# A change to a kernel

A Trainium2 kernel in Tile. Each change is traced through the code before it is run; then its result is given, and at the end why.

## The inputs

From the reference program:

~~~python
D_MODEL = 1024
BATCH = 1
SEQ = 128
DEPTH = 2
DEC_BATCH = 1
DEC_SEQ = 512
PAST_LEN = 128
GRID_W = 64
D_MIX = D_MODEL
MIX_W = D_MIX // 4
CHUNK = 128
EPS = 1e-6
SSD_HEAD_DIM = 64
SSD_HEADS = MIX_W // SSD_HEAD_DIM
SSD_GROUPS = 2
SSD_STATE = 64
SSD_CONV = 4
SSD_XBC = MIX_W + 2 * SSD_GROUPS * SSD_STATE
SSD_COLS = MIX_W + SSD_XBC + 2 * SSD_HEADS
RET_HEADS = 4
RET_HEAD_DIM = MIX_W // RET_HEADS
ROPE_BASE = 10000.0
RET_COLS = 4 * MIX_W
S5_GROUP_CH = 16
S5_GROUPS = MIX_W // S5_GROUP_CH
S5_STATE = 64
S5_COLS = MIX_W
LRU_BLOCKS = 4
LRU_BLOCK = MIX_W // LRU_BLOCKS
LRU_CONV = 4
LRU_C = 8.0
LRU_COLS = 2 * MIX_W
IN_COLS = SSD_COLS + RET_COLS + S5_COLS + LRU_COLS
D_FF = ((8 * D_MODEL // 3 + 127) // 128) * 128
FFN_CONV = 3
kernel_name = 'hybrid_diffusion_parallel_ssm_step'
_first_inputs = setup_inputs
_narrow_inputs = setup_inputs
~~~

The reference program's inputs, by name, type and shape:

~~~text
x_prompt: float32 [1, 128, 1024]
x_sample: float32 [1, 512, 1024]
state_ssd: float32 [1, 2, 2, 4, 64, 64]
state_ret: float32 [1, 2, 2, 4, 64, 64]
state_s5: float32 [1, 2, 2, 16, 64, 2]
state_lru: float32 [1, 2, 2, 256]
c: float32 [1, 1024]
c_ctx: float32 [1024]
norm1_w: float32 [2, 1024]
norm2_w: float32 [2, 1024]
mod_w: float32 [2, 1024, 6144]
mod_b: float32 [2, 6144]
w_in: float32 [2, 1024, 2568]
ssd_conv_w: float32 [2, 4, 512]
ssd_conv_b: float32 [2, 512]
ssd_dt_bias: float32 [2, 2, 4]
ssd_a_log: float32 [2, 2, 4]
ssd_d: float32 [2, 4]
ssd_norm_w: float32 [2, 256]
ret_gn_w: float32 [2, 256]
s5_lam_re: float32 [2, 2, 16, 64]
s5_lam_im: float32 [2, 2, 16, 64]
s5_log_step: float32 [2, 2, 16]
s5_b_re: float32 [2, 16, 64, 16]
s5_b_im: float32 [2, 16, 64, 16]
s5_c_re: float32 [2, 16, 16, 64]
s5_c_im: float32 [2, 16, 16, 64]
s5_d: float32 [2, 256]
s5_glu_w: float32 [2, 256, 512]
lru_conv_w: float32 [2, 4, 256]
lru_conv_b: float32 [2, 256]
lru_wa: float32 [2, 2, 4, 64, 64]
lru_ba: float32 [2, 2, 4, 64]
lru_wx: float32 [2, 2, 4, 64, 64]
lru_bx: float32 [2, 2, 4, 64]
lru_lambda: float32 [2, 2, 256]
w_out: float32 [2, 1024, 1024]
ffn_w_up: float32 [2, 1024, 5632]
ffn_conv_w: float32 [2, 3, 2816]
ffn_conv_b: float32 [2, 2816]
ffn_w_down: float32 [2, 2816, 1024]
final_norm_w: float32 [1024]
~~~

## The kernel

This version passes the check below. Parts that the changes do not touch are left out, as marked.

~~~python
from contextlib import ExitStack
import numpy as np
import concourse.bass as bass
import concourse.tile as tile
from concourse import mybir
from concourse._compat import with_exitstack
F32 = mybir.dt.float32
F32R = mybir.dt.float32r
I32 = mybir.dt.int32
AF = mybir.ActivationFunctionType
ALU = mybir.AluOpType
PSUM = bass.MemoryType.PSUM
DRAM = bass.MemoryType.DRAM
P = 128
NT = 640
PGW = 648
PGB = 656
P0, S0 = 2, 133
EPS = 1e-6
L = 2
HALF = ((0, 320), (320, 320))
HO = (1, 0)
SEG = (((0, 128, P0), (128, 192, S0)), ((0, 320, S0 + 192),))
CSEG = (((0, 128, 1), (128, 192, 0)), ((0, 320, 0),))
GRP = (6, 6, 6, 4)
NF = 22
TB = 81
SK = 2
PB = "b"
EXTRA = ''
TBA = 1
PCP = 1
TSC = 1
TSZ = 1
TSR = 1
LB = 1
FPS = 2
MR = 'C'
ORDER = ("s5 gb lru lru gb ssd ssd z lru ssd z ret ret ssd ret ssd ret ret ret ret",
         "s5 ssd gb lru ssd lru gb z lru ssd z ret ssd ret ret ssd ret ret ret ret")
RAWS = 5
SPLITS = 5
_PAR = [
    ("norm1", 8), ("norm2", 8), ("mod_b", 48), ("scw", 16), ("scb", 4), ("dtb", 8), ("alog", 8),
    ("sd", 2), ("snw", 2), ("gnw", 2), ("lre", 16), ("lim", 16), ("lst", 16), ("s5i", 32),
    ("lcw", 8), ("lcb", 2), ("lba", 4), ("lbx", 4), ("lam", 4), ("lri", 4), ("fcw", 66), ("fcb", 22),
]
PAR = {}
_o = 0
for _n, _w in _PAR:
    PAR[_n] = (_o, _w)
    _o += _w
NPAR = _o
_CST = [
    ("idn", 128), ("ones", 128), ("triU", 128), ("triL", 128), ("cen", 128), ("j64", 128),
    ("rdec", 512), ("rrow", 512), ("rtail", 8), ("rcd", 4),
]
CST = {}
_o = 0
for _n, _w in _CST:
    CST[_n] = (_o, _w)
    _o += _w
NCST = _o
@with_exitstack
def hybrid_kernel(ctx: ExitStack, tc: tile.TileContext, I, O, dbg=None):
    nc = tc.nc
    fresh, last = {}, {}
    hold = [None, None]
    sec = ["start"]
    class Eng:
        def __init__(self, e):
            self.e = e
        def __getattr__(self, name):
            f = getattr(self.e, name)
            def call(*a, **k):
                r = f(*a, **k)
                if dbg is not None and hasattr(r, "ins"):
                    dbg[r.ins.name] = sec[0]
                out = a[0] if a else k.get("out", k.get("out_ap"))
                tag = fresh.pop(out.tensor.name, None)
                ins = r.ins
                order = mybir.DependencyInfo(mybir.DependencyClass.NoSync, mybir.DependencyReason.SCHED_ONLY)
                if tag is not None:
                    if tag in last:
                        tc.add_manual_dep(ins, last[tag], order, reason="tiles in order")
                    last[tag] = ins.name
                if hold[0] is not None:
                    tc.add_manual_dep(ins, hold[0], order, reason="after")
# ... lines 89 to 91 left out
    V, G, A, T, SP = Eng(nc.vector), Eng(nc.gpsimd), Eng(nc.scalar), Eng(nc.tensor), Eng(nc.sync)
    def pool(name, bufs=1, **kw):
        return ctx.enter_context(tc.tile_pool(name=name, bufs=bufs, **kw))
# ... lines 95 to 100 left out
    PAGES = {"A": 12, "B": 12, "C": 12, "Ya": 2, "Yb": 2, "Yc": 2, "Yd": 2, "H": 16}
    if EXTRA:
        PAGES[EXTRA] += 1
    BANKS = {"mm": 3, "a": 1, "b": 2, "c": 1, "mod": 1}
    def page(tag, dt=F32, name="pg"):
        t = pgp.tile([P, PGB if tag == "B" else PGW], dt, tag=tag, name=name, bufs=PAGES[tag])
        fresh[t.tensor.name] = tag
        return t
    def paged(tag, shape, name, dt=F32):
        n = int(np.prod(shape))
        t = page(tag, dt, name)[:, :n]
        if len(shape) == 1:
            return t
        names = "abcd"[:len(shape)]
        return t.rearrange(f"p ({' '.join(names)}) -> p {' '.join(names)}", **dict(zip(names[1:], shape[1:])))
    def bank(tag):
        t = psp.tile([P, 512], F32, tag=tag, name=tag, bufs=BANKS[tag])
        fresh[t.tensor.name] = tag
        return t
    def r2f(ap):
        return ap.bitcast(F32)
    ct = cst.tile([P, NCST], F32, name="ct")
    ret0 = CST["rdec"][0]
    def load_consts(part):
        w = slice(0, ret0) if part == 0 else slice(ret0, NCST)
        SP.dma_start(ct[:, w], I["cst"][:, w])
    def C(name):
        o, w = CST[name]
        return ct[:, o:o + w]
    glob = cst.tile([P, 24], F32, name="glob")
    SP.dma_start(glob, I["glob"])
    par = [cst.tile([P, NPAR], F32, name=f"par{l}") for l in range(L)]
    SP.dma_start(par[0], I["par"][0])
    c_eps = cst.tile([P, 1], F32, name="c_eps")
    V.memset(c_eps, EPS)
    c_tiny = cst.tile([P, 1], F32, name="c_tiny")
    V.memset(c_tiny, 1e-30)
    idn = C("idn")
    def pr(l, name, i=0, n=None):
        o, w = PAR[name]
        return par[l][:, o + i:o + (w if n is None else i + n)]
    x = [None] * 8
    xd = [drm.tile([8, P, NT], F32, name=f"xd{l}") for l in range(L)]
    def load_x(l):
        for k in range(8):
            x[k] = page("B", name="x")[:, :NT]
            SP.dma_start(x[k], I["x"][k] if l == 0 else xd[l][k])
    lo_eng = [G, V]
    lo_i = [0]
    def wsplit(ap, n, cut=512, le=None, tag=None):
        out = []
        for c0 in range(0, n, cut):
            w = min(cut, n - c0)
            raw = wp.tile([P, 512], F32, tag="raw", name="raw", bufs=RAWS)
            SP.dma_start(raw[:, :w], ap[:, c0:c0 + w])
            if tag:
                hi, lo = page(tag, F32R, "whi")[:, :512], page(tag, F32R, "wlo")[:, :512]
            else:
                hi = wp.tile([P, 512], F32R, tag="hi", name="hi", bufs=SPLITS)
                lo = wp.tile([P, 512], F32R, tag="lo", name="lo", bufs=SPLITS)
            A.copy(hi[:, :w], raw[:, :w])
            lo_i[0] += 1
            (le or lo_eng[lo_i[0] % len(lo_eng)]).tensor_tensor(lo[:, :w], raw[:, :w], r2f(hi[:, :w]), op=ALU.subtract)
            out.append((c0, c0 + w, hi, lo))
        return out
    def split(src, hi, lo, eng=None):
        A.copy(hi, src)
        (eng or G).tensor_tensor(lo, src, r2f(hi), op=ALU.subtract)
    def mm3(ps, wh, wl, mh, ml, first, last):
        T.matmul(ps, wh, mh, start=first, stop=False)
        T.matmul(ps, wh, ml, start=False, stop=False)
        T.matmul(ps, wl, mh, start=False, stop=last)
    def col_tile(w, act, nk=8, width=128, halves=(0, 1), col=None, ks=None, out=None):
        col = col or (lambda k: k * width)
        some = ks or range(nk)
        old = sec[0]
        sec[0] = old + "*"
        out = [out] if out is not None else [bank("mm") for _ in halves]
        for c0, c1, hi, lo in w:
            ks = [k for k in some if c0 <= col(k) < c1]
            for ps, h in zip(out, halves):
                o, n = HALF[h]
                for k in ks:
                    c = slice(col(k) - c0, col(k) - c0 + width)
                    mm3(ps[:width, :n], hi[:, c], lo[:, c], act[k][0][:, o:o + n], act[k][1][:, o:o + n],
                        k == 0, k == nk - 1)
        sec[0] = old
        return out
    def first_tiles(units, act, steps=None):
        ws = [wsplit(u, 1024, le=G) for u in units]
        out = [[None, None] for _ in ws]
        for ks in steps or ():
            for h in HO:
                for i, (w, o) in enumerate(zip(ws, out)):
                    if o[h] is None:
                        o[h] = bank("a" if i and h == HO[1] else "mm")
                    col_tile(w, act, halves=(h,), ks=ks, out=o[h])
        if steps:
# ... lines 199 to 203 left out
    s4 = cst.tile([P, 8, 32], F32, name="s4")
    G.memset(s4, 0.0)
    A.activation(s4[:, :, 0:2], glob[:, 8:24].rearrange("p (k c) -> p k c", c=2), AF.Silu)
    mod0 = cst.tile([P, 2, 8, 2], F32, name="mod0")
    modT = [[mod0[:, c] if l == 0 and c < 2 else cst.tile([P, 8, 2], F32, name=f"mod{l}_{c}") for c in range(6)]
            for l in range(L)]
    def mod_turn(ps):
        rows = smp.tile([P, 512], F32, tag="modtt", name="modtt")[:, 0:256]
        A.copy(rows, ps[:, 0:256])
        for i in range(2):
            T.transpose(ps[:, 256 + 128 * i:384 + 128 * i], rows[:, 128 * i:128 * i + 128], idn)
        return ps[:, 256:512]
    def mod_first(q):
        ps = bank("mod")
# ... lines 218 to 226 left out
        src = mod_turn(ps).rearrange("p (k j r) -> p j k r", k=2, j=4)[:, :, :, 0:2]
        ks = slice(2 * q, 2 * q + 2)
        V.tensor_tensor(mod0[:, :, ks], src[:, 0:2],
                        pr(0, "mod_b", 0, 16).rearrange("p (c k) -> p c k", c=2)[:, :, ks].unsqueeze(3).to_broadcast(
# ... lines 231 to 233 left out
    def mod_units(l, c, pages):
        ps = bank("mod")
        after = mybir.DependencyInfo(mybir.DependencyClass.Sync, mybir.DependencyReason.DATA)
        n = 2 if pages == "B" else 1
        for k0 in range(0, 8, n):
            raws = [page(pages, name="mraw")[:, :512] for _ in range(2 * n)]
            dmas = [SP.dma_start(raws[i], I["mod_w"][l, c, k0 + i // 2, :, 512 * (i % 2):512 * (i % 2) + 512])
                    for i in range(2 * n)]
            for j in range(4 * n):
                k, b = k0 + j // 4, j % 4
                mm = T.matmul(ps[32 * b:32 * b + 32, 0:256], s4[:, k, :], raws[j // 2][:, 256 * (j % 2):256 * (j % 2) + 256],
                              start=k == 0, stop=k == 7, tile_position=(0, 32 * b))
                if j // 2 < 2 * n - 1:
                    tc.add_manual_dep(mm.ins, dmas[-1].ins.name, after, reason="all at a time")
            if k < 7:
                yield
        src = mod_turn(ps).rearrange("p (i j r) -> p j i r", i=2, j=4)[:, :, :, 0:2]
        V.tensor_tensor(modT[l][c].rearrange("p (j i) r -> p j i r", i=2), src,
                        pr(l, "mod_b", c * 8, 8).rearrange("p (j i) -> p j i", i=2).unsqueeze(3).to_broadcast([P, 4, 2, 2]),
                        op=ALU.add)
        yield
    fill = []
    def mod_queue(l, chunks, pages):
        for c in chunks:
            fill.append(mod_units(l, c, pages))
    fcount = [0]
    def filler(n=1, skip=False):
        if skip:
            fcount[0] += 1
            if fcount[0] % SK:
                return
        old = sec[0]
        sec[0] = "mod"
        while n and fill:
            try:
                next(fill[0])
                n -= 1
            except StopIteration:
                fill.pop(0)
        sec[0] = old
    def drain():
        while fill:
            filler()
    amul = [[cst.tile([P, 8, 2], F32, name=f"am{l}_{i}") for i in range(2)] for l in range(L)]
    def mod_scale(l, i, ks=slice(0, 8)):
        nw = pr(l, "norm1" if i == 0 else "norm2")[:, ks]
        am = amul[l][i][:, ks]
        V.scalar_tensor_tensor(am, modT[l][1 + 3 * i][:, ks], 1.0,
                               nw.unsqueeze(2).to_broadcast([P, ks.stop - ks.start, 2]), op0=ALU.add, op1=ALU.mult)
        V.tensor_scalar(am, am, -0.5, None, op0=ALU.mult)
    def rsqrt_of(ms, q, p, out):
        A.activation(q, ms, AF.Abs_reciprocal_sqrt, bias=c_eps)
        V.scalar_tensor_tensor(p, ms, EPS, q, op0=ALU.add, op1=ALU.mult)
        V.tensor_tensor(p, p, q, op=ALU.mult)
        V.scalar_tensor_tensor(out, p, -3.0, q, op0=ALU.add, op1=ALU.mult)
    class Norm:
        def __init__(self):
            self.acc = page("Ya", name="nacc")
            self.rs = page("Ya", name="nrs")
        def add(self, k, h, tag="mod", tail=False):
            o, n = HALF[h]
            acc = self.acc[:, o:o + n]
# ... lines 296 to 300 left out
            if k < 7 or h == HO[0]:
                (G if k in (1, 3, 5) and not tail else V).tensor_tensor(acc, acc, sq, op=ALU.add)
            if k < 7:
                return
            ps = bank(tag)[:, :n]
            T.matmul(ps, C("ones"), acc, start=True, stop=h == HO[0])
            if h == HO[1]:
                T.matmul(ps, C("ones"), sq, start=False, stop=True)
            rsqrt_of(ps, acc, sq, self.rs[:, o:o + n])
        def first(self):
            pss = [bank("b")[:, :HALF[h][1]] for h in HO]
            for k in range(8):
                for ps, h in zip(pss, HO):
                    o, n = HALF[h]
                    sq = page("Yb", name="nsq")[:, :n]
                    A.activation(sq, x[k][:, o:o + n], AF.Square, scale=1.0 / 32.0)
                    T.matmul(ps, C("ones"), sq, start=k == 0, stop=k == 7)
            for ps, h in zip(pss, HO):
                o, n = HALF[h]
                rsqrt_of(ps, self.acc[:, o:o + n], page("Yb", name="nsq")[:, :n], self.rs[:, o:o + n])
        def apply(self, l, i, h, hh, ks=range(8)):
            am, sh = amul[l][i], modT[l][3 * i]
            o, n = HALF[h]
            for k in ks:
                t = page("Yc" if k % 4 < 2 else "Yd", name="nt")
                hi, lo = [v[:, o:o + n] for v in hh[k]]
                for a, w, c in CSEG[h]:
                    w = slice(a, a + w)
                    V.scalar_tensor_tensor(t[:, w], x[k][:, o:o + n][:, w], am[:, k, c:c + 1], self.rs[:, o:o + n][:, w],
                                           op0=ALU.mult, op1=ALU.mult)
                for a, w, c in CSEG[h]:
                    w = slice(a, a + w)
                    A.activation(hi[:, w], t[:, w], AF.Identity, bias=sh[:, k, c:c + 1])
                for a, w, c in CSEG[h]:
                    w = slice(a, a + w)
                    if k % 2:
                        A.activation(t[:, w], t[:, w], AF.Identity, bias=sh[:, k, c:c + 1])
                    else:
                        V.scalar_tensor_tensor(lo[:, w], t[:, w], sh[:, k, c:c + 1], r2f(hi[:, w]),
                                               op0=ALU.add, op1=ALU.subtract)
                if k % 2:
                    G.tensor_tensor(lo, t[:, :n], r2f(hi), op=ALU.subtract)
    def h_pages():
        return [(page("H", F32R, "hhi"), page("H", F32R, "hlo")) for _ in range(8)]
    def residual(m, h, ps, gate):
        o, n = HALF[h]
        for a, w, c in CSEG[h]:
            xs = x[m][:, o + a:o + a + w]
            V.scalar_tensor_tensor(xs, ps[:, a:a + w], gate[:, m, c:c + 1], xs, op0=ALU.mult, op1=ALU.add)
    def zero_pads(pg):
        G.memset(pg[:, 0:2], 0.0)
        G.memset(pg[:, 130:133], 0.0)
        G.memset(pg[:, 645:648], 0.0)
    EVP = 400
    def evac(pss, pg, rows=P):
        with tc.high_priority(EVP):
            for h in range(2):
                o, n = HALF[h]
                A.copy(pg[:rows, o:o + n], pss[h][:rows, :n])
    def evac_padded(pss, pg):
        zero_pads(pg)
        with tc.high_priority(EVP):
            for h in range(2):
                for a, w, d in SEG[h]:
                    A.copy(pg[:, d:d + w], pss[h][:, a:a + w])
    def conv(src, dst, w, b, left, ntap, act=True):
        n = 643
        for i in range(ntap):
            s = src[:, 2 + i - left:2 + i - left + n]
            d = dst[:, 2:2 + n]
            if i == 0 and act:
                A.activation(d, s, AF.Identity, scale=w[:, i:i + 1], bias=b)
            elif i == 0:
                V.tensor_scalar(d, s, w[:, i:i + 1], b, op0=ALU.mult, op1=ALU.add)
            else:
                V.scalar_tensor_tensor(d, s, w[:, i:i + 1], d, op0=ALU.mult, op1=ALU.add)
    cnt = {}
    def sm(shape, dt=F32):
        n = int(np.prod(shape))
        w, k = (16, 22) if n <= 16 else (32, 10) if n == 32 else (40, 12)
        cnt[w] = cnt.get(w, 0) + 1
        t = smp.tile([P, n], dt, tag=f"s{w}_{cnt[w] % k}", name="s")
        return t if len(shape) == 1 else t.rearrange("p (a b) -> p a b", b=shape[1])
    def s_tt(a, b, op, out=None):
        out = sm(a.shape[1:]) if out is None else out
        V.tensor_tensor(out, a, b, op=op)
        return out
    def s_ts(a, s0, op0, s1=None, op1=None, out=None, dt=F32):
        out = sm(a.shape[1:], dt) if out is None else out
        if op1 is None:
            V.tensor_scalar(out, a, s0, None, op0=op0)
        else:
            V.tensor_scalar(out, a, s0, s1, op0=op0, op1=op1)
        return out
    def s_stt(a, s, b, op0, op1, out=None):
        out = sm(a.shape[1:]) if out is None else out
        V.scalar_tensor_tensor(out, a, s, b, op0=op0, op1=op1)
        return out
    M_, A_, S_ = ALU.mult, ALU.add, ALU.subtract
    MAGIC = 12582912.0
    def s_exp(xin, out=None):
        xc = s_ts(xin, 88.0, ALU.min, -87.0, ALU.max)
        k = s_ts(xc, 1.4426950408889634, M_, MAGIC, A_)
        s_ts(k, MAGIC, S_, out=k)
        r = s_stt(k, -0.693359375, xc, M_, A_, out=xc)
        s_stt(k, 2.12194440e-4, r, M_, A_, out=r)
        p = s_ts(r, 1.0 / 5040.0, M_)
        for c in (1.0 / 720, 1.0 / 120, 1.0 / 24, 1.0 / 6, 0.5, 1.0):
            p = s_stt(p, c, r, A_, M_, out=p)
        p = s_ts(p, 1.0, A_, out=p)
        e = s_ts(k, 127.0, A_, 8388608.0, M_, dt=I32)
        return s_tt(p, e.bitcast(F32), M_, out=out)
    def s_log1p(t, out=None):
        d = s_ts(t, 2.0, A_)
        V.reciprocal(d, d)
        s = s_tt(t, d, M_, out=d)
        s2 = s_tt(s, s, M_)
        p = s_ts(s2, 1.0 / 17, M_)
        for c in (1.0 / 15, 1.0 / 13, 1.0 / 11, 1.0 / 9, 1.0 / 7, 1.0 / 5, 1.0 / 3):
            p = s_stt(p, c, s2, A_, M_, out=p)
        p = s_stt(p, 1.0, s, A_, M_, out=p)
        return s_ts(p, 2.0, M_, out=out)
    def s_softplus(xin, sign=1.0, out=None):
        y = s_ts(xin, sign, M_)
        na = s_stt(y, -1.0, y, M_, ALU.min)
        e = s_exp(na, out=na)
        lg = s_log1p(e)
        return s_stt(y, 0.0, lg, ALU.max, A_, out=out)
    def s_cis(th, out):
# ... lines 430 to 449 left out
        g1 = s_ts(m, 0.5, ALU.is_ge)
# ... lines 451 to 453 left out
        s_tt(g1, g3, S_, out=sg[:, 0])
# ... lines 455 to 459 left out
        return s_tt(cs, sg, M_, out=out)
    def p_cmul(a, b, out, conj=False):
        t, u = sm([2, 16]), sm([2, 16])
        s_tt(a[:, 0:1].to_broadcast([P, 2, 16]), b, M_, out=t)
        s_tt(a[:, 1:2].to_broadcast([P, 2, 16]), b[:, ::-1], M_, out=u)
        s_tt(t[:, 0], u[:, 0], A_ if conj else S_, out=out[:, 0])
        if conj:
            s_tt(u[:, 1], t[:, 1], S_, out=out[:, 1])
        else:
            s_tt(t[:, 1], u[:, 1], A_, out=out[:, 1])
        return out
    def p_sq(a, out):
        t = s_tt(a, a, M_)
        s_stt(a[:, 0], 2.0, a[:, 1], M_, M_, out=out[:, 1])
        s_tt(t[:, 0], t[:, 1], S_, out=out[:, 0])
        return out
    s5d = []
    for l in range(L):
        s5d.append((drm.tile([8, P, 512], F32, name=f"wb{l}"), drm.tile([8, P, 512], F32, name=f"wc{l}"),
                    drm.tile([8, P, PGB], F32, name=f"tb{l}"), drm.tile([16, 16, 15, 16], F32, name=f"zz{l}")))
    s5x0 = [cst.tile([P, 16, 2, 2], F32, name=f"s5x0_{l}") for l in range(L)]
    s5ph = [cst.tile([P, 2, 16], F32, name=f"s5ph_{l}") for l in range(L)]
    DH = (slice(0, 64), slice(64, 128))
    def s5_prep(l):
        wb, wc, tb, zz = s5d[l]
        p1, p2, p3, pc = ("C", "C", "C", "C") if l else ("A", "B", "B", "Yc")
        def keep(name, shape):
            return smp.tile([P] + shape, F32, tag=f"k_{name}", name=name)
        def cmul(a, b, out, tmp, conj=False):
            for i in range(2):
                V.tensor_tensor(out[i], a[i], b[0], op=M_)
                V.tensor_tensor(tmp[i], a[1 - i], b[1], op=M_)
                V.tensor_tensor(out[i], out[i], tmp[i], op=S_ if (i == 1) == conj else A_)
# ... lines 493 to 608 left out
            def wide(t):
                return t[:, o:o + 4].unsqueeze(2).to_broadcast([P, 4, 8, 16])
            def pwr(t):
                return t[:, o:o + 4, :].unsqueeze(3).to_broadcast([P, 4, 8, 16])
            def big(tag):
                return paged(p3, [4, 8, 16], tag)
# ... lines 615 to 657 left out
    def s5_mixer(l, hh, y, steps):
        u = []
        yield
        tiles = first_tiles([I["w_in"][l, 4 + i] for i in range(2)], hh, steps)
# ... lines 662 to 686 left out
        fin = smp.tile([P, 2, 16], F32, tag="s5fin", name="s5fin")
        yt = []
        W = 4 * TB
        def block(t, g):
            z = zz[:, g]
            SP.dma_start(t, bass.AP(tensor=z.tensor, offset=z.offset, ap=[[16, 8], [3840, 16], [1, 128]]))
# ... lines 693 to 701 left out
            def gi(t):
                return t.rearrange("p (g i c) -> p g i c", g=2, i=2)
# ... lines 704 to 771 left out
        st = smp.tile([P, 2, 16], F32, tag="s5st", name="s5st")
# ... lines 773 to 793 left out
    def lru_mixer(l, hh, y):
# ... lines 795 to 797 left out
        kk = smp.tile([P, 4], F32, tag="lkk", name="lkk")
        s_softplus(pr(l, "lam"), -1.0, out=kk)
        V.tensor_scalar(kk, kk, 2.0, None, op0=M_)
        k2 = smp.tile([P, 4], F32, tag="lk2", name="lk2")
        V.tensor_scalar(k2, kk, -2.0, None, op0=M_)
        hb = smp.tile([P, 8], F32, tag="lhb", name="lhb")
        V.tensor_scalar(hb[:, 0:4], pr(l, "lba"), 0.5, None, op0=M_)
        V.tensor_scalar(hb[:, 4:8], pr(l, "lbx"), 0.5, None, op0=M_)
        st = smp.tile([P, 2, 2], F32, tag="lst", name="lst")
        n = 644
        hs = []
        for i in range(2):
            yield
            pss = col_tile(wsplit(I["w_in"][l, i], 1024), hh)
            raw = page("A", name="lraw")
            evac_padded(pss, raw)
# ... lines 814 to 817 left out
            for d in range(2):
                o = 2 * d + i
                gt = []
                for ax in range(2):
                    t = page("A", name="lg")
                    for h in range(2):
                        ps = bank("mod" if l and h else "a")
                        T.matmul(ps[:, 0:322], gw[d][:, ax, i, :], xr[:, 2 + 322 * h:324 + 322 * h], start=True, stop=True)
                        A.activation(t[:, 2 + 322 * h:324 + 322 * h], ps[:, 0:322], AF.Tanh, scale=0.5,
                                     bias=hb[:, 4 * ax + o:4 * ax + o + 1])
                    gt.append(t)
                th = page("A", name="lT")[:, 2:2 + n]
                tr = gt[0][:, 2:2 + n]
                A.activation(th, tr, AF.Tanh, scale=kk[:, o:o + 1], bias=kk[:, o:o + 1])
                A.activation(tr, tr, AF.Exp, scale=k2[:, o:o + 1], bias=k2[:, o:o + 1])
                ds.append((th, tr, gt[1]))
            if LB:
                hold[0] = hold[1]
# ... lines 836 to 859 left out
        SP.dma_start(O["st_lru"][l], st)
        yield
        for i in range(2):
            for a, w, s in ((0, 128, P0), (128, 512, S0)):
                G.tensor_tensor(y[i][:, a:a + w], y[i][:, a:a + w], hs[i][:, s:s + w], op=M_)
    def gates(l, hh, units, out, func):
        for i in range(2):
            yield
            pss = col_tile(wsplit(I["w_in"][l, units[i]], 1024), hh)
            for h in range(2):
                o, w = HALF[h]
                if func is None:
                    A.activation(out[i][:, o:o + w], pss[h][:, :w], AF.Tanh, scale=0.5)
                    V.scalar_tensor_tensor(out[i][:, o:o + w], out[i][:, o:o + w], 1.0, pss[h][:, :w], op0=A_, op1=M_)
                else:
                    A.activation(out[i][:, o:o + w], pss[h][:, :w], func)
        yield
    def chunk_cols(k):
        return P0 if k == 0 else S0 + 128 * (k - 1)
    def tokens(src, cols, tag, put):
        for k0, n in ((0, 1), (1, 4)):
            ps = bank(tag)
            for k in range(n):
                c = cols(k0 + k)
                T.transpose(ps[:, 128 * k:128 * k + 128], src[:, c:c + 128], idn)
            put(ps[:, 0:128 * n].rearrange("p (k c) -> p k c", c=128), k0, n)
    def enter_states(tag, btag, src, t, lhs, rhs, cd, out):
        S = [paged(tag, [4, 128], "S") for _ in range(2)]
# ... lines 888 to 890 left out
        for d in range(2):
            ps = bank(btag)
            for j in range(4):
                k = 0 if j == 0 else j if d == 0 else 5 - j
                T.matmul(ps[:, 128 * j:128 * j + 128], lhs[:, k], rhs[d][:, k], start=True, stop=True)
            blk = [slice(64 * g, 64 * g + 64) for g in range(2)]
            for j in range(3):
                ck = j if d == 0 else 3 - j
# ... lines 899 to 902 left out
            for b in blk:
                A.copy(out[b, d], ps[b, b])
        return S
    cumd = [drm.tile([40, P], F32, name=f"cumd{l}") for l in range(L)]
    def ssd_mixer(l, hh, y):
        dr = smp.tile([P, 8, 8], F32, tag="dtraw", name="dtraw")
        SP.dma_start(dr, I["w_dt"][l].rearrange("p (k c) -> p k c", c=8))
        dw = smp.tile([P, 8, 16], F32R, tag="dtw", name="dtw")
        V.tensor_copy(dw[:, :, 0:8], dr)
        V.tensor_tensor(dw[:, :, 8:16], dr, r2f(dw[:, :, 0:8]), op=S_)
        yield
        if TSC:
            V.tensor_scalar(pr(l, "scw", 0, 20), pr(l, "scw", 0, 20), 0.5, None, op0=M_)
        dtc = page("C", name="dtc")
        old = sec[0]
        sec[0] = old + "*"
        for o, n in HALF:
            ps = bank("mm")
            for k in range(8):
                for j in range(2):
                    T.matmul(ps[:16, :n], dw[:, k], hh[k][j][:, o:o + n], start=k + j == 0, stop=k + j == 8)
            A.copy(dtc[0:16, o:o + n], ps[:16, :n])
        sec[0] = old
        ps = bank("c")
        for t in range(5):
# ... lines 928 to 932 left out
        dt = smp.tile([P, 40], F32, tag="dt", name="dt")
# ... lines 934 to 936 left out
        la = smp.tile([P, 5, 8], F32, tag="la", name="la")
        V.tensor_tensor(la, dt3, na.unsqueeze(1).to_broadcast([P, 5, 8]), op=M_)
        V.tensor_scalar(la, la, -1.0, None, op0=M_)
        ps = bank("c")
# ... lines 941 to 943 left out
        cum = smp.tile([P, 5, 8], F32, tag="cum", name="cum")
# ... lines 945 to 947 left out
        ncum = smp.tile([P, 5, 4], F32, tag="ncum", name="ncum")
# ... lines 949 to 952 left out
        ps = bank("c")
        T.transpose(ps[0:40, 0:128], cr_.rearrange("p a b -> p (a b)"), idn)
        A.copy(dtc[0:40, 0:128], ps[0:40, 0:128])
        SP.dma_start(cumd[l], dtc[0:40, 0:128])
        V.tensor_tensor(tl, pv[:, 2], cum, op=S_)
# ... lines 958 to 960 left out
        cd = smp.tile([P, 5, 2, 2], F32, tag="scd", name="scd")
# ... lines 962 to 964 left out
        tw = smp.tile([P, 2, 2, 5, 2], F32, tag="tw", name="tw")
# ... lines 966 to 968 left out
        def conv_tile(u, i):
            pss = col_tile(wsplit(I["w_in"][l, u], 1024), hh)
            rw = page("C", name="sraw")
            evac_padded(pss, rw)
            xc = page("C", name="sxc")
            conv(rw, xc, pr(l, "scw", 4 * i, 4), pr(l, "scb", i, 1), 2, 4)
            if TSC:
                A.activation(rw[:, 2:645], xc[:, 2:645], AF.Tanh)
                V.scalar_tensor_tensor(xc[:, 2:645], rw[:, 2:645], 1.0, xc[:, 2:645], op0=A_, op1=M_)
            else:
                A.activation(xc[:, 2:645], xc[:, 2:645], AF.Silu)
            return xc
        yield
        bt = conv_tile(6, 2)
        yield
        cr = conv_tile(7, 3)
        gp = [paged("C", [5, 128], "sG") for _ in range(2)]
        for g in range(2):
            rows = slice(64 * g, 64 * g + 64)
            for k0, n in ((0, 4), (4, 1)):
                ps = bank("c")
                for k in range(n):
                    c0 = chunk_cols(k0 + k)
                    T.matmul(ps[:, 128 * k:128 * k + 128], bt[rows, c0:c0 + 128], cr[rows, c0:c0 + 128], start=True,
                             stop=True)
                A.copy(gp[g][:, k0:k0 + n], ps[:, 0:128 * n].rearrange("p (k c) -> p k c", c=128))
        btok = paged("C", [5, 128], "btok")
        tokens(bt, chunk_cols, "c", lambda ps, k0, n: A.copy(btok[:, k0:k0 + n], ps))
        so = smp.tile([P, 2, 2, 64], F32, tag="sso", name="sso")
        for t in range(2):
            yield
            xt = conv_tile(8 + 2 * t, t)
            xk = paged("C", [5, 128], "xk")
            tokens(xt, chunk_cols, "c", lambda ps, k0, n: A.copy(xk[:, k0:k0 + n], ps))
            xs = [paged("C", [5, 128], "sxs") for _ in range(2)]
            for d in range(2):
                G.tensor_tensor(xs[d].rearrange("p k (g c) -> p k g c", g=2), xk.rearrange("p k (g c) -> p k g c", g=2),
                                tw[:, d, t].unsqueeze(3).to_broadcast([P, 5, 2, 64]), op=M_)
            S = enter_states("C", "c", I["st_ssd"][l], t, btok, xs, lambda d, k: cd[:, k, d, t:t + 1], so[:, :, t])
            gtag = "a" if t else "c"
            for k in range(5):
                c0 = chunk_cols(k)
                cb = page("C", name="scb")
                r = 8 * k + 4 * t
# ... lines 1013 to 1015 left out
                for g in range(2):
                    h = 2 * g + t
                    hs = slice(128 * g, 128 * g + 128)
                    A.activation(e[:, hs], cb[:, hs], AF.Identity, bias=ncum[:, k, h:h + 1])
                    V.scalar_tensor_tensor(e[:, hs], cb[:, 256 + 128 * g:384 + 128 * g], cum[:, k, 4 + h:5 + h], e[:, hs],
                                           op0=S_, op1=ALU.min)
                    A.activation(dm[:, hs], C("triL"), AF.Copy, scale=dt3[:, k, 4 + h:5 + h])
                    V.scalar_tensor_tensor(dm[:, hs], C("triU"), dt3[:, k, h:h + 1], dm[:, hs], op0=M_, op1=A_)
                A.activation(e, e, AF.Exp)
                if k:
                    ce = cb[:, 0:512].rearrange("p (d c) -> p d c", d=2)[:, :, 0:128]
                    for g in range(2):
                        rows = slice(64 * g, 64 * g + 64)
                        A.activation(ce[rows], cb[rows, 0:512].rearrange("p (d g c) -> p d g c", d=2, g=2)[:, :, g, :], AF.Exp)
                    V.tensor_tensor(ce, ce, cr[:, c0:c0 + 128].unsqueeze(1).to_broadcast([P, 2, 128]), op=M_)
                G.tensor_tensor(e, e, dm, op=M_)
                for g in range(2):
                    hs = slice(128 * g, 128 * g + 128)
                    V.tensor_tensor(dm[:, hs], e[:, hs], gp[g][:, k], op=M_)
                out = bank(gtag)[:, 0:128]
                for g in range(2):
                    w = slice(64 * g, 64 * g + 64)
                    T.matmul(out[w], xk[:, k, w], dm[:, 128 * g:128 * g + 128], start=True, stop=k == 0,
                             tile_position=(0, 64 * g))
                if k:
                    for d in range(2):
                        T.matmul(out, S[d][:, k - 1], ce[:, d], start=False, stop=d == 1)
                V.scalar_tensor_tensor(xt[:, c0:c0 + 128], xt[:, c0:c0 + 128], pr(l, "sd", t, 1), out, op0=M_, op1=A_)
            for a, w, s in ((0, 128, P0), (128, 512, S0)):
                V.tensor_tensor(y[t][:, a:a + w], y[t][:, a:a + w], xt[:, s:s + w], op=M_)
        SP.dma_start(O["st_ssd"][l], so)
        nw = smp.tile([P, 2], F32, tag="snw", name="snw")
# ... lines 1048 to 1062 left out
    def ret_mixer(l, hh, y):
# ... lines 1064 to 1067 left out
        so = smp.tile([P, 2, 2, 64], F32, tag="rso", name="rso")
        cosp, sinp = page("A", name="rcos"), page("A", name="rsin")
        SP.dma_start(cosp[:, :512], I["rot"][0])
        SP.dma_start(sinp[:, :512], I["rot"][1])
        def rotated(u):
            pss = col_tile(wsplit(I["w_in"][l, u], 1024), hh)
            q = page("A", name="rq")
            evac(pss, q)
            sw = page("A", name="rsw")
            V.stream_shuffle(sw[:, :512], q[:, 128:640], swap)
            V.tensor_tensor(sw[:, :512], sw[:, :512], sinp[:, :512], op=M_)
            G.tensor_tensor(q[:, 128:640], q[:, 128:640], cosp[:, :512], op=M_)
            V.tensor_tensor(q[:, 128:640], q[:, 128:640], sw[:, :512], op=A_)
            return q
        def attend(t, q, kx):
            ktok = paged("A", [5, 128], "ktok")
            tokens(kx, lambda k: 128 * k, "b", lambda ps, k0, n: A.copy(ktok[:, k0:k0 + n], ps))
            vs = [paged("A", [5, 128], "rvs") for _ in range(2)]
            for d in range(2):
                for g in range(2):
                    w = slice(64 * g, 64 * g + 64)
                    A.activation(vs[d][:, :, w], vk[t][:, :, w], AF.Copy, scale=rtail[:, d, 2 * t + g:2 * t + g + 1])
            S = enter_states("A", "b", I["st_ret"][l], t, ktok, vs, lambda d, k: rcd[:, d, t:t + 1], so[:, :, t])
            qe = [paged("A", [4, 128], "qe") for _ in range(2)]
            for d in range(2):
                G.tensor_tensor(qe[d], q[:, 128:640].rearrange("p (k c) -> p k c", c=128),
                                rrow[:, d, t, :].unsqueeze(1).to_broadcast([P, 4, 128]), op=M_)
            m = [paged("A", [5, 128], "rM") for _ in range(2)]
            for k0, n in ((0, 4), (4, 1)):
                pss = [bank("b") for _ in range(2)]
                for k in range(n):
                    cs = slice(128 * (k0 + k), 128 * (k0 + k) + 128)
                    for g in range(2):
                        rows = slice(64 * g, 64 * g + 64)
                        T.matmul(pss[g][:, 128 * k:128 * k + 128], kx[rows, cs], q[rows, cs], start=True, stop=True)
                for g in range(2):
                    V.tensor_tensor(m[g][:, k0:k0 + n], pss[g][:, 0:128 * n].rearrange("p (k c) -> p k c", c=128),
                                    C("rdec")[:, 256 * t + 128 * g:256 * t + 128 * g + 128].unsqueeze(1).to_broadcast(
                                        [P, n, 128]), op=M_)
            for k0, n in ((0, 1), (1, 4)):
                ps = bank("b")
                for k in range(k0, k0 + n):
                    out = ps[:, 128 * (k - k0):128 * (k - k0) + 128]
                    for g in range(2):
                        w = slice(64 * g, 64 * g + 64)
                        T.matmul(out[w], vk[t][:, k, w], m[g][:, k], start=True, stop=k == 0, tile_position=(0, 64 * g))
                    if k:
                        for d in range(2):
                            T.matmul(out, S[d][:, k - 1], qe[d][:, k - 1], start=False, stop=d == 1)
                A.copy(y[t][:, 128 * k0:128 * (k0 + n)], ps[:, 0:128 * n])
        yield
        q = rotated(12)
        yield
        kx = rotated(13)
        yield
        units = wsplit(I["w_in"][l, 14], 1024) + wsplit(I["w_in"][l, 15], 1024)
        vk = [paged("Yc", [5, 128], "rv") for _ in range(2)]
        for c0 in (0, 2, 4):
            n = min(2, 5 - c0)
            ps = bank("mm")
            old = sec[0]
            sec[0] = old + "*"
            for c in range(n):
                for k in range(8):
                    hi, lo = units[k // 2][2:]
                    w = slice((k % 2) * 256, (k % 2) * 256 + 256)
                    mh, ml = [v[:, 128 * (c0 + c):128 * (c0 + c) + 128] for v in hh[k]]
                    o = ps[:, 256 * c:256 * c + 256]
                    T.matmul(o, mh, hi[:, w], start=k == 0, stop=False)
                    T.matmul(o, mh, lo[:, w], start=False, stop=False)
                    T.matmul(o, ml, hi[:, w], start=False, stop=k == 7)
            sec[0] = old
            for i in range(2):
                A.copy(vk[i][:, c0:c0 + n], ps[:, 0:256 * n].rearrange("p (c w) -> p c w", w=256)[:, :, 128 * i:128 * i + 128])
        attend(0, q, kx)
        yield
        q = rotated(16)
        yield
        kx = rotated(17)
        gg = [page("A", name="rg") for _ in range(2)]
        gt = gates(l, hh, (18, 19), gg, None if TSR else AF.Silu)
        next(gt)
        for _ in range(2):
            yield
            next(gt)
        attend(1, q, kx)
        SP.dma_start(O["st_ret"][l], so)
        nw = smp.tile([P, 2], F32, tag="rnw", name="rnw")
        V.tensor_scalar(nw, pr(l, "gnw"), -0.25 if TSR else -0.5, None, op0=M_)
        for t in range(2):
            sq, sp = page("A", name="rsq"), page("A", name="rsp")
            for h in range(2):
                o, n = HALF[h]
                ps = bank("b")
                T.matmul(ps[:, :n], C("cen"), y[t][:, o:o + n], start=True, stop=True)
                A.copy(y[t][:, o:o + n], ps[:, :n])
                A.activation(sq[:, o:o + n], ps[:, :n], AF.Square)
                ps = bank("b")
                T.matmul(ps[:, :n], C("j64"), sq[:, o:o + n], start=True, stop=True)
                rs = sq[:, o:o + n]
                rsqrt_of(ps[:, :n], rs, sp[:, o:o + n], rs)
                V.scalar_tensor_tensor(rs, rs, nw[:, t:t + 1], y[t][:, o:o + n], op0=M_, op1=M_)
                V.tensor_tensor(y[t][:, o:o + n], rs, gg[t][:, o:o + n], op=M_)
    def step(name, g):
        old = sec[0]
        sec[0] = name
        more = next(g, 0) is None
        sec[0] = old
        return more
    def layer(l, norm):
        sec[0] = f"norm{l}"
        hh = h_pages()
        steps = [range(2 * q, 2 * q + 2) for q in range(4)] if l == 0 else None
        for ks in steps or (range(8),):
            if l == 0 and ks[0]:
                mod_first(ks[0] // 2)
            for h in HO:
                norm.apply(l, 0, h, hh, ks)
        normed = hold[1]
        ys = {n: [page(tag, name="y" + n) for _ in range(2)] for n, tag in (("lru", "Ya"), ("ssd", "Yb"))}
        ys["s5"], ys["ret"] = [], []
        gens = {"s5": s5_mixer(l, hh, ys["s5"], steps), "lru": lru_mixer(l, hh, ys["lru"]), "ssd": ssd_mixer(l, hh, ys["ssd"]),
                "ret": ret_mixer(l, hh, ys["ret"]), "gb": gates(l, hh, (2, 3), ys["lru"], AF.Gelu_apprx_tanh),
                "z": gates(l, hh, (9, 11), ys["ssd"], None if TSZ else AF.Silu)}
        for n in gens:
            if n != "ret":
                step(n + str(l), gens[n])
            if l == 0 and n == "s5":
                step("s50", gens[n])
                sec[0] = "prep"
                for i, _ in enumerate(s5_prep(0)):
                    if i == 1:
                        hold[0] = normed
                hold[0] = None
        order = ORDER[l].split()
        for i, n in enumerate(order):
            if n == "ret" and "ret" not in order[:i]:
                if l == 0:
                    drain()
                ys["ret"] += [page("Yd", name="yret") for _ in range(2)]
                step(n + str(l), gens[n])
            step(n + str(l), gens[n])
            if i == 0 and l == 0:
                load_x(0)
            if l == 0 and i >= 1:
                filler(FPS)
        for n in gens:
            assert not step(n + str(l), gens[n])
        drain()
        if l == 0:
            mod_scale(0, 1)
        else:
            load_x(l)
        sec[0] = f"wout{l}"
        def parts(n, tag):
            r = []
            for t in ys[n]:
                h, lo = page(tag, F32R, "yhi"), page(tag, F32R, "ylo")
                split(t[:, :NT], h[:, :NT], lo[:, :NT], V)
                r.append((h, lo))
            return r
        act = parts("lru", "H") + parts("s5", "H")
        for m in range(8):
            pss = col_tile(wsplit(I["w_o1"][l, m], 512), act, nk=4)
            for h in range(2):
                residual(m, h, pss[h], modT[l][2])
        act = parts("ssd", "C") + parts("ret", "A")
        norm = Norm()
        h2 = h_pages()
        us = {}
        pss = {}
        for k0, k1 in ((0, 3), (3, 4)):
            for m in range(3):
                if m not in us:
                    us[m] = wsplit(I["w_o2"][l, m], 512, tag="C")
                pss[m], = col_tile(us[m], act, nk=4, halves=HO[:1], ks=range(k0, k1), out=pss.get(m))
        for h in HO:
            for m in range(8):
                if m not in us:
                    us[m] = wsplit(I["w_o2"][l, m], 512, tag="C" if m < 4 else None)
                ps = pss.pop(m) if m in pss else col_tile(us[m], act, nk=4, halves=(h,))[0]
                residual(m, h, ps, modT[l][2])
                norm.add(m, h)
            norm.apply(l, 1, h, h2)
        f = 0
        if l + 1 < L:
# ... lines 1254 to 1256 left out
        for gi, gn in enumerate(GRP):
            aa = []
            if gi == 1 and l + 1 < L:
                prep = s5_prep(l + 1)
            sec[0] = f"up{l}"
            for k in range(gn):
                if f == 0:
                    gs = first_tiles([I["up"][l, 0], I["up"][l, 2]], h2)
                elif f > 1:
                    gs = [col_tile(wsplit(I["up"][l, 2 * f], 1024), h2)]
                filler(1, True)
                raw = page("Ya", name="fraw")
                evac_padded(gs.pop(0), raw)
                c = page("Yb", name="fc")
                conv(raw, c, pr(l, "fcw", 3 * f, 3), pr(l, "fcb", f, 1), 1, 3, False)
                A.activation(c[:, 2:645], c[:, 2:645], AF.Silu)
                if f == NF - 1:
                    A.activation(c_tiny, c[:, 2:3], AF.Abs_reciprocal_sqrt, scale=0.0, bias=c_eps)
                pu = col_tile(wsplit(I["up"][l, 2 * f + 1], 1024), h2)
                filler(1, True)
                a = page("Yc", name="fa")
                for h in range(2):
                    o, n = HALF[h]
                    for b, w, s in SEG[h]:
                        V.tensor_tensor(a[:, o + b:o + b + w], c[:, s:s + w], pu[h][:, b:b + w], op=M_)
                ah, al = page("A", F32R, "fah"), page("A", F32R, "fal")
                split(a[:, :NT], ah[:, :NT], al[:, :NT], V)
                aa.append((ah, al))
                f += 1
                if gi and l + 1 < L:
                    hold[0] = hold[1]
                    sec[0] = "prep"
                    next(prep, 0)
                    sec[0] = f"up{l}"
                    hold[0] = None
            last = gi == len(GRP) - 1
            sec[0] = f"down{l}"
            ws = {}
            n2 = 8 if last else 2
            for m, hs in [(m, (0, 1)) for m in range(8 - n2)] + [(m, (h,)) for h in HO for m in range(8 - n2, 8)]:
                if m not in ws:
                    ws[m] = wsplit(I["dn"][gi][l, m], gn * 128, 512 if last else 384, tag="C" if last and m < 4 else None)
                pss = col_tile(ws[m], aa, nk=gn, halves=hs)
                for h, ps in zip(hs, pss):
                    residual(m, h, ps, modT[l][5])
                    if last:
                        norm.add(m, h, tail=l + 1 == L and h == HO[1])
                        if l + 1 == L:
                            o, n = HALF[h]
                            A.activation(x[m][:, o:o + n], x[m][:, o:o + n], AF.Copy, scale=fnw[:, m:m + 1])
                filler(1, True)
                if last and l + 1 < L and hs[-1] == (0 if m >= 8 - n2 else 1):
                    SP.dma_start(xd[l + 1][m], x[m])
        sec[0] = "prep"
        if l + 1 < L:
            assert next(prep, 0) == 0
            drain()
            mod_scale(l + 1, 0)
            mod_scale(l + 1, 1)
        return norm
    sec[0] = "init"
    fnw = smp.tile([P, 8], F32, tag="fnw", name="fnw")
    V.tensor_scalar(fnw, glob[:, 0:8], -0.5, None, op0=M_)
# ... lines 1320 to 1327 left out
    for l in range(L):
        norm = layer(l, norm)
    sec[0] = "fin"
    for i, h in enumerate(HO):
        o, n = HALF[h]
# ... lines 1333 to 1336 left out
_PERM = np.concatenate([np.arange(0, 64), np.arange(128, 192), np.arange(64, 128), np.arange(192, 256)])
def constants():
    c = np.zeros((P, NCST), np.float32)
    def put(name, v):
        o, w = CST[name]
        c[:, o:o + w] = np.asarray(v, np.float64).reshape(P, w)
# ... lines 1343 to 1385 left out
def layout(inp):
    n = {k: np.asarray(v) for k, v in inp.items()}
    D = {}
# ... lines 1389 to 1395 left out
    def cols(a):
        return np.swapaxes(a.reshape(a.shape[:-1] + (-1, P)), -1, -2)
    par = np.zeros((L, P, NPAR), np.float32)
    def put(name, v):
        o, w = PAR[name]
        par[:, :, o:o + w] = v.reshape(L, P, w)
# ... lines 1402 to 1413 left out
    def dn(a):
        return a.transpose(0, 1, 3, 2).reshape(L, P, 16)
# ... lines 1416 to 1431 left out
    D["mod_w"] = n["mod_w"].reshape(L, 8, P, 6, 1024).transpose(0, 3, 1, 2, 4)
    w = n["w_in"].reshape(L, 8, P, 2568)
    def unit(c):
        return w[..., c].transpose(0, 2, 1, 3).reshape(L, P, 1024)
    def halfk(c):
        return [w[:, 4 * u:4 * u + 4][..., c].transpose(0, 2, 1, 3).reshape(L, P, 1024) for u in range(2)]
    def tiles(base, perm=np.arange(256)):
        return [unit(base + perm[128 * i:128 * i + 128]) for i in range(len(perm) // 128)]
# ... lines 1440 to 1445 left out
    us += [rq[0], rk[0]] + halfk(r + 512 + np.arange(256)) + [rq[1], rk[1]] + tiles(r + 768)
    D["w_in"] = np.stack(us, axis=1)
    D["w_dt"] = w[..., 768:776].transpose(0, 2, 1, 3).reshape(L, P, 64)
    wo = n["w_out"]
# ... lines 1450 to 1458 left out
    def both(re, im):
        a = np.stack([re, im], axis=1).transpose(0, 3, 1, 2, 4)
        return np.concatenate([a, a], axis=1)
# ... lines 1462 to 1474 left out
    def states(a, head):
        o = np.zeros((L, 2, 64, 2, 2, 2, 64), np.float32)
        for t in range(2):
            for q in range(2):
                o[:, q, :, :, t, q, :] = a[:, :, head(t, q)].transpose(0, 2, 1, 3)
        return o.reshape(L, P, 2, 2, 128)
# ... lines 1481 to 1483 left out
OUTS = {"y": (P, 8, NT), "st_ssd": (L, P, 2, 2, 64), "st_ret": (L, P, 2, 2, 64),
        "st_s5": (L, P, 2, 16), "st_lru": (L, P, 2, 2)}
def unlayout(r):
    y = r["y"].transpose(2, 1, 0).reshape(NT, 1024)
    yp, ys = y[:128][None], y[128:][None]
    def states(a, head):
        a = a.reshape(L, 2, 64, 2, 2, 64)
        o = np.zeros((L, 2, 4, 64, 64), a.dtype)
        for t in range(2):
            for q in range(2):
                o[:, :, head(t, q)] = a[:, q, :, :, t].transpose(0, 2, 1, 3)
        return o[None]
    ssd = states(r["st_ssd"], lambda t, q: 2 * q + t)
    ret = states(r["st_ret"], lambda t, q: 2 * t + q)
    s5 = r["st_s5"].reshape(L, 2, 64, 2, 16).transpose(0, 1, 4, 2, 3)[None]
    lru = r["st_lru"].transpose(0, 2, 3, 1).reshape(L, 2, 256)[None]
    return tuple(np.ascontiguousarray(a) for a in (yp, ys, ssd, ret, s5, lru))
def kernel(**inputs):
    import concourse.bacc as bacc
    from concourse.bass_utils import run_bass_kernel_spmd
    nc = bacc.Bacc("TRN2", target_bir_lowering=False, num_devices=1)
    arrays, I, O = {}, {}, {}
    for name, a in layout(inputs).items():
        arrays[f"in_{name}"] = a
        I[name] = nc.dram_tensor(f"in_{name}", a.shape, mybir.dt.from_np(a.dtype), kind="ExternalInput").ap()
    I["dn"] = [I.pop(f"dn{g}") for g in range(len(GRP))]
    for name, s in OUTS.items():
        O[name] = nc.dram_tensor(f"out_{name}", s, F32, kind="ExternalOutput").ap()
# ... lines 1512 to 1516 left out
~~~

## The check

Each version is built for the chip and then run in the instruction-level simulator with its race detector on. The run must end, and the outputs must be finite and agree with the reference within bounds. A version can fail by a data race, a semaphore race, a deadlock, NaN or inf, wrong values, a read of memory that it has not written, or a refusal by the build. The simulator fills memory that was never written with NaN and refuses most reads of bytes that still belong to an earlier tile. Tile gives a tile its slot at its first write; tiles of one tag take their slots in the order in which the code first writes them, while other ready work may be reordered; a deadlock over slots is found when the kernel is built. The race detector takes semaphore waits and drains, with what follows from them, as order. Queue order serves between TensorE's matmuls and transposes, except in the row-tile case below; on another engine it does not order a compute instruction's write after an earlier compute instruction's read, whatever the distance. It also counts as data races, when nothing orders them, two engines on one PSUM bank and 32-partition quadrant, reads included; two matmuls from different row tiles of one tiling mode into one bank and quadrant; and two Pool instructions in which different Q7 cores both read or both write the same 16 partitions, the cores being counted from each operand's start partition. A wait on an engine's compute instruction covers its earlier compute instructions. Most reads of SBUF or PSUM bytes last written under another tensor's name are refused, padding included.

## Change 1, to the kernel above

~~~diff
--- before.py
+++ after.py
@@ -36,8 +36,10 @@
 LB = 1
 FPS = 2
 MR = 'C'
-ORDER = ("s5 gb lru lru gb ssd ssd z lru ssd z ret ret ssd ret ssd ret ret ret ret",
+ORDER = ("s5 lru gb lru ssd ssd ssd ret ret ret ssd z gb z lru ret ssd ret ret ret ret ret",
          "s5 ssd gb lru ssd lru gb z lru ssd z ret ssd ret ret ssd ret ret ret ret")
+RET = (("q0", "k0", "v", "g0", "g1", "a0", "q1", "k1", "a1"),
+       ("q0", "k0", "v a0", "q1", "k1", "g0", "g1 a1"))
 RAWS = 5
 SPLITS = 5
 _PAR = [
@@ -1115,42 +1117,44 @@
                         for d in range(2):
                             T.matmul(out, S[d][:, k - 1], qe[d][:, k - 1], start=False, stop=d == 1)
                 A.copy(y[t][:, 128 * k0:128 * (k0 + n)], ps[:, 0:128 * n])
-        yield
-        q = rotated(12)
-        yield
-        kx = rotated(13)
-        yield
-        units = wsplit(I["w_in"][l, 14], 1024) + wsplit(I["w_in"][l, 15], 1024)
-        vk = [paged("Yc", [5, 128], "rv") for _ in range(2)]
-        for c0 in (0, 2, 4):
-            n = min(2, 5 - c0)
-            ps = bank("mm")
-            old = sec[0]
-            sec[0] = old + "*"
-            for c in range(n):
-                for k in range(8):
-                    hi, lo = units[k // 2][2:]
-                    w = slice((k % 2) * 256, (k % 2) * 256 + 256)
-                    mh, ml = [v[:, 128 * (c0 + c):128 * (c0 + c) + 128] for v in hh[k]]
-                    o = ps[:, 256 * c:256 * c + 256]
-                    T.matmul(o, mh, hi[:, w], start=k == 0, stop=False)
-                    T.matmul(o, mh, lo[:, w], start=False, stop=False)
-                    T.matmul(o, ml, hi[:, w], start=False, stop=k == 7)
-            sec[0] = old
-            for i in range(2):
-                A.copy(vk[i][:, c0:c0 + n], ps[:, 0:256 * n].rearrange("p (c w) -> p c w", w=256)[:, :, 128 * i:128 * i + 128])
-        attend(0, q, kx)
-        yield
-        q = rotated(16)
-        yield
-        kx = rotated(17)
-        gg = [page("A", name="rg") for _ in range(2)]
-        gt = gates(l, hh, (18, 19), gg, None if TSR else AF.Silu)
-        next(gt)
-        for _ in range(2):
+        vk, qk, gg = [], {}, []
+        def values():
+            units = wsplit(I["w_in"][l, 14], 1024) + wsplit(I["w_in"][l, 15], 1024)
+            vk[:] = [paged("Yc", [5, 128], "rv") for _ in range(2)]
+            for c0 in (0, 2, 4):
+                n = min(2, 5 - c0)
+                ps = bank("mm")
+                old = sec[0]
+                sec[0] = old + "*"
+                for c in range(n):
+                    for k in range(8):
+                        hi, lo = units[k // 2][2:]
+                        w = slice((k % 2) * 256, (k % 2) * 256 + 256)
+                        mh, ml = [v[:, 128 * (c0 + c):128 * (c0 + c) + 128] for v in hh[k]]
+                        o = ps[:, 256 * c:256 * c + 256]
+                        T.matmul(o, mh, hi[:, w], start=k == 0, stop=False)
+                        T.matmul(o, mh, lo[:, w], start=False, stop=False)
+                        T.matmul(o, ml, hi[:, w], start=False, stop=k == 7)
+                sec[0] = old
+                for i in range(2):
+                    A.copy(vk[i][:, c0:c0 + n], ps[:, 0:256 * n].rearrange("p (c w) -> p c w", w=256)[:, :, 128 * i:128 * i + 128])
+        def part(n):
+            if n in "q0 k0 q1 k1":
+                qk[n] = rotated({"q0": 12, "k0": 13, "q1": 16, "k1": 17}[n])
+            elif n == "v":
+                values()
+            elif n in "a0 a1":
+                attend(int(n[1]), qk.pop("q" + n[1]), qk.pop("k" + n[1]))
+            else:
+                if not gg:
+                    gg[:] = [page("A", name="rg") for _ in range(2)]
+                    part.g = gates(l, hh, (18, 19), gg, None if TSR else AF.Silu)
+                    next(part.g)
+                next(part.g)
+        for turn in RET[l]:
             yield
-            next(gt)
-        attend(1, q, kx)
+            for n in turn.split():
+                part(n)
         SP.dma_start(O["st_ret"][l], so)
         nw = smp.tile([P, 2], F32, tag="rnw", name="rnw")
         V.tensor_scalar(nw, pr(l, "gnw"), -0.25 if TSR else -0.5, None, op0=M_)
@@ -1201,10 +1205,11 @@
                 hold[0] = None
         order = ORDER[l].split()
         for i, n in enumerate(order):
-            if n == "ret" and "ret" not in order[:i]:
+            if n == "ret" and "a0" in RET[l][order[:i].count("ret")]:
                 if l == 0:
                     drain()
                 ys["ret"] += [page("Yd", name="yret") for _ in range(2)]
+            if n == "ret" and "ret" not in order[:i]:
                 step(n + str(l), gens[n])
             step(n + str(l), gens[n])
             if i == 0 and l == 0:
~~~

### Trace

1. The diff, hunk by hunk.
 - `ORDER[0]` gets a new order of turns for layer 0, with 22 words in place of 20. `ORDER[1]` is unchanged.
 - `RET` is new: nine turns for layer 0 and seven for layer 1.
 - `ret_mixer`'s straight body becomes `values()`, `part(n)` and a loop over `RET[l]`. The touched pages are tag "A" (12 slots) and "Yc" (2 slots), with banks "mm" and "b".
 - `layer` now makes the "Yd" pages of `ys["ret"]`, and calls `drain()`, before the turn that holds "a0". The extra first step of `ret` stays at the first `ret`.

2. Do the turn counts match? `ret_mixer` prints one `yield` per entry of `RET[l]`. Layer 0 has `ret` at positions 7, 8, 9, 15, 17, 18, 19, 20, 21. That is nine steps plus one opening step, so ten calls meet nine yields and the tenth call ends the generator. Layer 1 has seven `ret` words and seven turns. `assert not step(...)` holds for `ret` in both.

3. Does `part` dispatch properly? "g0" is no substring of "q0 k0 q1 k1", and "v" is none either. "a0" and "a1" go to `attend`, while "g0" and "g1" fall to the last branch. At "g0" `gg` is empty, so `next(part.g)` runs twice: the first reaches the opening yield of `gates` and the second does unit 18. At "g1" one `next` does unit 19. `vk[:] =` fills the list that `attend` closes over. This closes.

4. Does `ys["ret"]` exist before `attend(0)`? The index is `order[:i].count("ret")`, which is 5 at position 18 in layer 0, and `RET[0][5]` is "a0". In layer 1 the index 2 gives "v a0", which contains "a0". Pages are appended to the same list object that `ret_mixer` holds, before the step runs. `drain()` still goes just ahead of them.

5. Slots of "A" around layer 0's attends. At "a0" the live pages are `cosp`, `sinp` (still wanted by `rotated(16)`), q0, k0 and two of `gg`: 6. `ktok` makes 7, `vs` 9, `S` 11. `qe` takes the twelfth slot, and then slots freed by `ktok` and `vs`, whose last readers are the matmuls of `enter_states`. With `m` the sum is 6 + 2 + 2 + 2 = 12. That equals `PAGES["A"]`, so the printed pages just fit. Whether the pages of `s5_mixer` or `enter_states` add to this lies in left-out lines; no claim is made on that.

6. Earlier overlap in "A": `hs` of `lru` (2 pages) now lives until position 14, beside `cosp`, `sinp`, q0, k0 and one `rsw`. That is 7, so it fits.

7. `lru` against `gb`. `lru` stands at 1, 3, 14 and `gb` at 2, 12. The third `lru` step runs `G.tensor_tensor(y[i][:, a:a + w], y[i][:, a:a + w], hs[i][:, s:s + w], op=M_)`, which reads `ys["lru"]`. `gates` for `gb` has written `out[0]` at 2 and `out[1]` at 12, both ahead of 14. This closes.

8. `ssd` against `z`: is the same relation kept? `ssd_mixer` multiplies in place into `y[t]`, and `z` is `gates(l, hh, (9, 11), ys["ssd"], ...)`, the writer of those pages. The printed yields of `ssd_mixer` are: after `dw`; before `bt = conv_tile(6, 2)`; before `cr = conv_tile(7, 3)`; and one at the top of each trip of `for t in range(2)`. That makes five.
 - The opening step in `for n in gens` stops at the first.
 - `ssd` at 4 does the dt work and stops ahead of `bt`.
 - `ssd` at 5 does `bt`.
 - `ssd` at 6 does `cr`, `gp` and `btok`, and stops at the top of t = 0.
 - `ssd` at 10 does t = 0 and stops at the top of t = 1.
 - `ssd` at 16 does t = 1 and the tail.

9. The steps of `z`: the opening step stops at the first yield of `gates` with nothing written. `z` at 11 writes `out[0]`, and `z` at 13 writes `out[1]`. So the first write of `ys["ssd"][0]` by `z` is traced at position 11.

10. Position 10 runs the end of trip t = 0: `V.tensor_tensor(y[t][:, a:a + w], y[t][:, a:a + w], xt[:, s:s + w], op=M_)` with t = 0, over columns 0:128 and 128:640. It reads `y[0]` at position 10, before `z` writes it at 11. In the removed order `z` stood at 7 and 10, and the fourth `ssd` at 13, so the read followed the write.

11. Could another instruction have written `ys["ssd"][0]`? The page comes from `page(tag, name="y" + n)` with tag "Yb", and `page` only makes the tile and enters it in `fresh`. There is no memset. The printed uses ahead of position 10 are the call of `gates`, which has not begun its work, and `ssd_mixer`, which touches `y` only in this multiply and perhaps in the left-out tail. `Norm.first` writes "Yb" pages, but as `nsq` tiles under other names.

12. Could an unseen yield shift the turns? The stretches left out of `ssd_mixer` ahead of the t loop are short ones within the dt arithmetic. Five printed yields and six calls match exactly, so the printed lines put t = 0 at position 10.

13. Does Tile's tracking rescue the order? Dependencies follow the order in which instructions are traced. The multiply is recorded first and is itself the first write of the tile, so the slot is given to it. The Tanh of `z` is recorded later as a write after that access. Nothing makes the multiply wait for `z`.

14. What the multiply reads: the slot's bytes were last written as an earlier "Yb" tile, such as `nsq`, or never. Both are refused as reads of memory the tile has not written. Were the run to go on, the later Tanh would also overwrite the t = 0 product, leaving `y[0]` a bare gate. For t = 1 the write at 13 precedes the read at 16, so that half is sound.

15. Layer 1: `z` at 7 and 10 precede `ssd` at 12 and 15. Nothing there changes.

16. Weighing: the read at position 10 of layer 0 is certain on every schedule, since program order fixes it. The tight sum of 12 in "A" is only a risk through unseen pages, and a deadlock there would be found at the build. The forecast is that the simulator refuses the first VectorE multiply into `ys["ssd"][0]`, as a read of bytes that still belong to an earlier tile.

Verdict before the run: it reads memory that it has not written, or goes out of bounds (chance of passing: 4 in 100).

### Result

The version read memory that it had not written, or went out of bounds.

~~~text
RuntimeError: Attempt to read data for sbuf tensor yssd_477 (id: 131) accessed memory that's potentially conflicting with
  - nsq_187 (line 108, id: 59)
~~~

## Trying a fix

Steps 10 and 14 found this fault: `yssd_477` (id 131) is `ys["ssd"][0]`, and `nsq_187` (id 59, line 108) is an earlier "Yb" tile. Layer 0's new `ORDER` must put the first `z` before the fourth `ssd`; swapping positions 10 and 11 suffices.

~~~diff
--- before.py
+++ after.py
@@ -37,5 +37,5 @@
 FPS = 2
 MR = 'C'
-ORDER = ("s5 lru gb lru ssd ssd ssd ret ret ret ssd z gb z lru ret ssd ret ret ret ret ret",
+ORDER = ("s5 lru gb lru ssd ssd ssd ret ret ret z ssd gb z lru ret ssd ret ret ret ret ret",
          "s5 ssd gb lru ssd lru gb z lru ssd z ret ssd ret ret ssd ret ret ret ret")
 RET = (("q0", "k0", "v", "g0", "g1", "a0", "q1", "k1", "a1"),
~~~

`z` at 10 writes all of `ys["ssd"][0]` before `ssd` at 11 multiplies it; `z` at 13 still precedes `ssd` at 16, and `gb` at 2 and 12 precedes `lru` at 14. No word is added, so the turn counts and the index of "a0" stay. The remaining risk is the full tag "A" at "a0", where six long-lived pages leave six for `attend`; a page in left-out lines of `enter_states` should be short-lived, so a pass is likely. Chance of passing: 86 in 100.

The patched version passed the check.

The pass confirms that swapping the two words cures the fault in the simulator: the gate is now written before the multiply reads it. It is not a quieted check, and the patched version was not run on a chip. Nothing of `RET` or of the later "a0" is given up. The forecast's worry over a page in left-out lines of `enter_states` was a guess; on that point the pass shows only that tag "A" suffices.

## Why change 1 failed

The deciding rules come from the check: a tile gets its slot at its first write, and the simulator refuses most reads of bytes that still belong to an earlier tile, this multiply's among them. In the removed order the first "z" stood ahead of the fourth "ssd", so the in-place multiply found its page written.

A chip would be harmed (not run): by the code, the multiply would use stale bytes of the slot, and the later writes of "z" would overwrite its product.

The trace in hindsight. The forecast was right, and by the true cause. Steps 8 to 10 decided it, and their counts hold: five yields of `ssd_mixer`, t = 0 at position 10, and the first write of "z" at 11.

Step 12 rests on left-out lines of `ssd_mixer`; the message fits its count. The result settles step 14's alternative: the bytes belonged to an `nsq` tile. The doubt of step 5 about "A" slots is settled too, since the patched version keeps the same `RET` and the same `ret` positions and passes.

To carry over. When a change reorders the turns of generators that share a page, count each generator's yields and see that the bytes of the page are written before every read of them, in place or not, for each index separately.
